# A change to a kernel

A Trainium2 kernel in raw Bass. Each change is traced through the code before it is run; then its result is given, and at the end why.

## The inputs

From the reference program:

~~~python
D_MODEL = 1024
BATCH = 1
SEQ = 512
DEPTH = 2
CHUNK = 64
HEAD_DIM = 64
NORM_EPS = 1e-6
D_RWKV = D_MODEL // 2
N_RWKV_HEADS = D_RWKV // HEAD_DIM
D_CONV = D_MODEL // 2
CONV_WIDTH = 31
LORA_DECAY = 64
LORA_ICLR = 64
LORA_GATE = 128
GN_EPS = 1e-5 * HEAD_DIM
CONV_LN_EPS = 1e-5
COLS_RWKV = 3 * D_RWKV + LORA_DECAY + LORA_ICLR + LORA_GATE
COLS_A = COLS_RWKV + 2 * D_CONV
N_FOX_HEADS = D_MODEL // HEAD_DIM
D_FOX = N_FOX_HEADS * HEAD_DIM
COLS_C = 4 * D_FOX + N_FOX_HEADS
Q_BLOCK = 128
D_FF = 2816
N_A_LAYERS = (DEPTH + 1) // 2
N_C_LAYERS = DEPTH // 2
GRID_W = 64
ROPE_THETA = 10000.0
EPS = 1e-6
MLA_HEADS = 6
MLA_NOPE = 64
MLA_ROPE = 32
MLA_V = 64
MLA_Q_RANK = 256
MLA_KV_RANK = 128
GQA_HEADS = 6
GQA_KV_HEADS = 2
GQA_DIM = 64
GMLP_GROUPS = 4
GMLP_DIM = 64
GMLP_CHUNK = 128
W_A = MLA_HEADS * MLA_V
W_B = GQA_HEADS * GQA_DIM
W_C = GMLP_GROUPS * GMLP_DIM
D_MIX = W_A + W_B + W_C
D_IN = 1568
MEM_TOKENS = 256
MEM_HEADS = 4
MEM_DIM = 128
CONV_W = 3
def setup_inputs(seed=0):
    out = dict(first_inputs(seed))
    for name, value in second_inputs(seed + 1).items():
        if name != "x":
            out[name + "_2"] = value
    return out
def setup_inputs(seed=0):
    import zlib
    import numpy as np
    out = dict(_drawn_inputs(seed))
    spreads = {}
    factors = {'a_lnx_g': 5.072,
     'c_q_norm_g': 7.198,
     'c_k_norm_g': 7.938,
     'mla_q_norm_2': 8.0,
     'gqa_q_norm_2': 8.0,
     'gqa_k_norm_2': 8.0,
     'gmlp_v_norm_2': 5.163,
     'gmlp_b_s_2': 5.412,
     'mem_x_norm_2': 8.0,
     'mem_kv_norm_2': 8.0,
     'ffn_conv_b_2': 8.0}
    for name, (base, spread) in spreads.items():
        noise = np.random.default_rng([zlib.crc32(name.encode()), seed]).standard_normal(out[name].shape)
        drawn = base * np.exp(spread * noise) if base else spread * noise
        out[name] = __import__('jax').numpy.asarray(drawn.astype(out[name].dtype))
    for name, factor in factors.items():
        out[name] = (out[name] * factor).astype(out[name].dtype)
    return out
~~~

## The kernel

This version passes the check below. Parts that the changes do not touch are left out, as marked.

~~~python
from contextlib import ExitStack
import numpy as np
import concourse.bass as bass
from concourse import mybir
ALU = mybir.AluOpType
ACT = mybir.ActivationFunctionType
AX = mybir.AxisListType
F32 = mybir.dt.float32
F32R = mybir.dt.float32r
P128 = 128
T = 512
TT = T // P128
# ... lines 13 to 15 left out
FT = FF // P128
# ... lines 17 to 55 left out
def build(nc, dram, out, phases, final=True):
    ctx = ExitStack()
    with ctx:
# ... lines 59 to 65 left out
        X = sb("X", [128, DT, T])
        HS = sb("HS", [128, 2 * DT, T])
        H, SC = HS[:, 0:DT, :], HS[:, DT:2 * DT, :]
        place["H"], place["SC"] = place["HS"], place["HS"] + 4 * DT * T
        HID = sb("HID", [128, FT, T])
# ... lines 71 to 73 left out
        WK = sb("WK", [128, 38, T])
        RS = sb("RS", [128, 2, T])
        VEC = sb("VEC", [128, NVEC])
        VH = sb("VH", [128, 96])
        OMU = sb("OMU", [128, 18])
        CON = sb("CON", [128, NCON])
        ST = sb("ST", [128, 3, 64])
        AS = sb("AS", [128, 4, 8])
        NRM = sb("NRM", [128, 2, TT])
        PST = sb("PST", [128, 2, TT])
        PS = ctx.enter_context(nc.psum_tensor("PS", [128, 8, 512], F32))
# ... lines 85 to 88 left out
        def S(name):
            if name not in sems:
                sems[name] = ctx.enter_context(nc.semaphore(name))
            return sems[name]
        def vec(name, i, n=1):
            o = VEC_OFF[name]
            return VEC[:, o + i:o + i + n] if isinstance(i, int) else VEC[:, bass.ds(i + o, n)]
        def con(name):
            return CON[:, CON_OFF[name]:CON_OFF[name] + dict(CON_SPEC)[name]]
        ident, ones, blk = con("ident"), con("ones"), con("blk")
# ... lines 99 to 103 left out
        for kind, idx in phases:
# ... lines 105 to 129 left out
        def panels(eng, where, body, start=0, count=None):
# ... lines 131 to 159 left out
        def split_lo(dve, slot, half, m):
            dve.wait_ge(S("w_hi"), m + 1)
            nc.vector.tensor_tensor(WLO[:, slot, :], RAW[:, slot, :], WHI[:, slot, :].bitcast(F32), ALU.subtract).then_inc(S("w_lo"), 1)
        def ahead(split, eng, p, s_):
            if isinstance(p.N, int) and p.N + s_ + 2 >= NT:
                return
            split(eng, p.nslot(s_), p.nhalf(s_) + 1, p.N + (s_ + 2))
# ... lines 167 to 171 left out
        def feature_hi(pe, p, s_, hi, ks, first, i=0, n=T, fresh=None):
# ... lines 173 to 187 left out
        def feature_piece(pe, p, s_, hi, lo, ks, first, last, i=0, n=T, fresh=None):
# ... lines 189 to 260 left out
        def token_piece(pe, p, s_, hi, lo, ks, cols, first, last, tiles=TT):
# ... lines 262 to 326 left out
        def early(pos):
            return pos > 0 and plan[pos - 1][0] in ("mixb", "mem", "ffnc")
        def late(pos):
# ... lines 330 to 386 left out
        def out_product(pe, kind, p, hi, lo, fresh, between=None):
# ... lines 388 to 525 left out
        def post_dve(dve, kind, where, m):
# ... lines 527 to 540 left out
            def add(k):
                dve.wait_ge(S("post_scaled"), DT * m + k + 1)
                nc.vector.tensor_tensor(X[:, k, :], X[:, k, :], F[:, k, :], ALU.add).then_inc(S("x_post"), 1)
# ... lines 544 to 569 left out
        def res_dve(dve, kind, where, after):
            for d in range(DT):
# ... lines 572 to 575 left out
                nc.vector.tensor_tensor(X[:, d, :], X[:, d, :], bank(p.slot), ALU.add).then_inc(S("panel_out"), 1)
# ... lines 577 to 579 left out
        def parts_act(act, made, at, n, hi0):
            for k in range(n):
                made(act, k)
                nc.scalar.activation(WK_R[:, hi0 + k, :], H[:, k, :], ACT.Copy).then_inc(S("mix_hi"), 1)
        def parts_dve(dve, at, n, hi0):
            for k in range(n):
                dve.wait_ge(S("mix_hi"), at + k + 1)
# ... lines 587 to 604 left out
        def ffn_act(act, n, b):
            apart = late(b["norm"])
            def one(p):
# ... lines 608 to 622 left out
                nc.scalar.activation(at_tile(WK_R, 8, p.e), at_tile(HID, 0, p.e), ACT.Copy).then_inc(S("hidden_hi"), 1)
# ... lines 624 to 644 left out
                nc.vector.tensor_tensor(up, bank(p.slot, 1), RS[:, 1, :], ALU.mult).then_inc(S("panel_out"), 1)
# ... lines 646 to 662 left out
        env = dict(nc=nc, S=S, X=X, H=H, HS=HS, SC=SC, HID=HID, WK=WK, WK_R=WK_R, SC_R=SC_R, H_LO=H_LO, HID_LO=HID_LO, XHI=XHI, RS=RS, VEC=VEC, VH=VH, OMU=OMU,
                   CON=CON, ST=ST, AS=AS, PS=PS, vec=vec, con=con, ident=ident, ones=ones, blk=blk, flat=flat,
                   panels=panels, load_pieces=load_pieces, pe_bank=pe_bank, bank=bank, eps=eps, dram=dram, group=group,
# ... lines 666 to 679 left out
        def _(sp):
            sp.dma_start(VEC[:], dram["vec"]).then_inc(S("vec_loaded"), 16)
            for i in range(DT // 2):
                sp.dma_start(X[:, 2 * i:2 * i + 2, :], dram["x"][:, 2 * i:2 * i + 2, :]).then_inc(S(f"x_loaded{i}"), 16)
# ... lines 684 to 696 left out
            else:
# ... lines 698 to 700 left out
                sp.dma_start(out, X[:]).then_inc(S("stored"), 16)
# ... lines 702 to 735 left out
        def _(dve):
            dve.wait_ge(S("vec_loaded"), 16)
            nc.vector.tensor_scalar(VH[:], vec("ng", 0, 96), 0.5, None, ALU.mult).then_inc(S("half_gains"), 1)
            nc.vector.tensor_scalar(OMU[:, 0:14], vec("mu", 0, 14), -1.0, 1.0, ALU.mult, ALU.add).then_inc(S("one_minus"), 1)
            nc.vector.tensor_scalar(OMU[:, 14:18], vec("k_a", 0, 4), -1.0, 1.0, ALU.mult, ALU.add).then_inc(S("one_minus"), 1)
# ... lines 741 to 799 left out
        self.P0, self.N0, self.e, self.P, self.N, self.half = P0, N0, e, P, N, half
# ... lines 801 to 807 left out
class Steps:
    def __init__(self, eng, sem, at=0):
        self.eng, self.sem, self.n = eng, sem, at
# ... lines 811 to 817 left out
def memory_attention(env, spec):
    S, PS, AS, nc, ident = env["S"], env["PS"], env["AS"], env["nc"], env["ident"]
    heads, n = spec["heads"], spec["keys"]
    N = heads * TT
# ... lines 822 to 840 stand in the diff
            pe.wait_ge(S("at_copied"), U + 1)
            if t == 0 and h >= 2:
                pe.wait_ge(S("mix_lo"), at + h - 1)
            for b in range(n // 128):
# ... lines 845 to 894 stand in the diff
    N = pairs * TT
    def unit(u):
        return u // TT, u % TT, keys(u % TT)
    def stat(i, U, n=2, j=0):
        o = 2 * (U % 4) + j
        return AS[:, i, o:o + n]
    SCORES, TURNED = spec.get("banks", ((2, 0), 4))
# ... lines 902 to 904 left out
    def scores(pe, U0, u):
        g, t, n = unit(u)
        U = U0 + u
        if u >= 2:
            pe.wait_ge(S("at_exp"), U - 1)
        products = spec["products"](g, t, n)
        for k, pair in enumerate(products):
            for i, (q, k_) in enumerate(pair):
                mm = pe.matmul(PS[:, score_banks(u).start + i, 0:n], q, k_, start=(k == 0), stop=(k == len(products) - 1))
        mm.then_inc(S("at_scores"), 1)
    def top(dve, U0, u):
        g, t, n = unit(u)
        U, banks = U0 + u, score_banks(u)
        dve.wait_ge(S("at_scores"), U + 1)
        if spec.get("causal") is not None:
            o = PS[:, banks, n - 128:n]
            nc.vector.tensor_tensor(o, o, spec["causal"].unsqueeze(1).to_broadcast([128, 2, 128]), ALU.add).then_inc(S("at_masked"), 1)
            dve.wait_ge(S("at_masked"), u + 1)
        nc.vector.reduce_max(stat(1, U), PS[:, banks, 0:n], AX.X, negate=True).then_inc(S("at_max"), 1)
    def exponential(act, U0, u):
        g, t, n = unit(u)
        U = U0 + u
        act.wait_ge(S("at_max"), U + 1)
        if u >= 4:
            act.wait_ge(S("at_turned"), U - 3)
        for i in range(2):
            e = nc.scalar.activation(spec["P"](u % 4, i)[:, 0:n], PS[:, score_banks(u).start + i, 0:n], ACT.Exp, bias=stat(1, U, 1, i),
                                     accum_out=stat(2, U, 1, i))
        e.then_inc(S("at_exp"), 1)
    def normalised(dve, U0, w):
        g, t, n = unit(w)
        dve.wait_ge(S("at_exp"), U0 + w + 1)
        nc.vector.reciprocal(stat(3, U0 + w), stat(2, U0 + w)).then_inc(S("at_recip"), 1)
        dve.wait_ge(S("at_recip"), U0 + w + 1)
        for i in range(2):
            p = spec["P"](w % 4, i)[:, 0:n]
            o = nc.vector.tensor_scalar(p, p, stat(3, U0 + w, 1, i), None, ALU.mult)
        o.then_inc(S("at_norm"), 1)
    def pe(pe, U0, norm0, out0, free=None, beside=None, released=None, begun=0):
        def turn(u):
            g, t, n = unit(u)
            U = U0 + u
            if u == 0 and free:
                pe.wait_ge(S("panel_out"), free)
            pe.wait_ge(S("at_norm"), norm0 + u + 1)
            if u >= 1:
                pe.wait_ge(S("at_copied"), U)
# ... lines 952 to 954 left out
            mm.then_inc(S("at_turned"), 1)
        def pv(u):
            g, t, n = unit(u)
            U = U0 + u
            pe.wait_ge(S("at_copied"), U + 1)
            if t == 0 and g >= 2:
                pe.wait_ge(S("at_out"), out0 + TT * (g - 1))
# ... lines 962 to 969 left out
        for u in range(begun, N + 4):
# ... lines 971 to 976 left out
            if beside:
                beside(u)
    def act(act, U0, out, beside=None, begun=0):
        for u in range(begun, N + 6):
            if 0 <= u - 3 < N:
                w = u - 3
                g, t, n = unit(w)
                act.wait_ge(S("at_turned"), U0 + w + 1)
                if w >= 2:
                    act.wait_ge(S("at_pv"), U0 + w - 1)
                nc.scalar.activation(spec["PT2"](w % 2)[:, :, 0:n], PS[:, TURNED:TURNED + 2, 0:n], ACT.Copy).then_inc(S("at_copied"), 1)
            if u < N:
                exponential(act, U0, u)
            if u >= 5 and (u - 5) % TT == TT - 1:
# ... lines 991 to 1001 stand in the diff
                dve.wait_ge(S("at_pv"), U0 + TT * (g + 1))
                if ready:
                    ready(g)
                spec["out"](g, PS[:, 6 + g % 2, :]).then_inc(S("at_out"), TT)
            if u >= 6 and (u - 6) % TT == TT - 1:
                if late:
                    late((u - 6) // TT)
            if beside:
                beside(u)
    return dict(pe=pe, act=act, dve=dve, n=N, scores=scores, top=top, exponential=exponential, normalised=normalised)
def turning(env, name, nf, src, rows=None, banks=(7, 3)):
    S, PS, ident = env["S"], env["PS"], env["ident"]
    rows = rows or (lambda f: 128)
    T_ = 4
    def pe(pe, at):
        for f in range(nf):
            if f >= 2:
                pe.wait_ge(S(name + "_placed"), at + f - 1)
            for t in range(T_):
                mm = pe.transpose(PS[0:rows(f), banks[f % 2], 128 * t:128 * t + 128], src(f, t), ident)
            mm.then_inc(S(name + "_turned"), 1)
    def reader(eng, at, put):
        for f in range(nf):
            eng.wait_ge(S(name + "_turned"), at + f + 1)
            put(f, PS[0:rows(f), banks[f % 2], :]).then_inc(S(name + "_placed"), 1)
    return pe, reader
def make_ffnc(env):
    S, PS, HID, SC, H, vec, nc = (env[k] for k in ("S", "PS", "HID", "SC", "H", "vec", "nc"))
    bank, panels = env["bank"], env["panels"]
# ... lines 1031 to 1035 left out
    def pe(pe, idx, n, b):
        g = env["group"](b, "ffnc", 0)
        panels(pe, g, lambda p: env["first_tiles"](pe, p, b["norm"], 2), 0, 1)
        panels(pe, g, lambda p: env["two_tiles"](pe, p), 1)
# ... lines 1040 to 1043 left out
    def act(act, idx, n, b):
        WK_R = env["WK_R"]
        def one(p, first=False, last=False):
            e = p.e
            for part in range(2):
                if part == 1 or first:
                    env["ahead"](env["split_hi"], act, p, part)
                if part == 0 and first:
                    env["norm_copy"](act, b["norm"], b["P"])
                if part == 0:
                    act.wait_ge(S("cgate_scaled"), e + (FT * n + 1))
                else:
                    act.wait_ge(S("panel_out"), p.P + 1)
                nc.scalar.activation(SC[:, 4 * p.slot + part, :], SC[:, 4 * p.slot + 2 + part, :], ACT.Identity,
                                     bias=vec("fcb", idx * 2 * FT + part * FT + e),
                                     scale=vec("fcw", (idx * 3 + 1) * 2 * FT + part * FT + e)).then_inc(S("centre_tap"), 1)
            act.wait_ge(S("conv_step"), e * 4 + (STEPS * n + 2))
            nc.scalar.activation(SC[:, 4 * p.slot, :], SC[:, 4 * p.slot, :], ACT.Silu).then_inc(S("csilu_done"), 1)
            if not last:
                env["ahead"](env["split_hi"], act, p, 2)
            act.wait_ge(S("hidden_made"), e + (FT * b["hidden"] + 1))
            nc.scalar.activation(at_tile(WK_R, 8, e), at_tile(HID, 0, e), ACT.Copy).then_inc(S("hidden_hi"), 1)
        ends_apart(act, env["group"](b, "ffnc", 0), one)
    def dve(dve, idx, n, b):
        WK_R, HID_LO = env["WK_R"], env["HID_LO"]
        def one(p, first=False, last=False):
            e = p.e
            for part in range(2):
                if part == 1 or first:
                    env["ahead"](env["split_lo"], dve, p, part)
                if part == 0 and first:
                    dve.wait_ge(S("norm_rs"), b["norm"] + 1)
                y, z = SC[:, 4 * p.slot + part, :], SC[:, 4 * p.slot + 2 + part, :]
                dve.wait_ge(S("piece_done"), p.N + (part + 1))
                scaled = nc.vector.tensor_tensor(z, bank(p.slot, part), env["RS"][:, 1, :], ALU.mult)
                if part == 0:
                    scaled.then_inc(S("cgate_scaled"), 1)
                    dve.wait_ge(S("cgate_scaled"), e + (FT * n + 1))
                else:
                    scaled.then_inc(S("panel_out"), 1)
                    dve.wait_ge(S("panel_out"), p.P + 1)
                dve.wait_ge(S("centre_tap"), e * 2 + (2 * FT * n + part + 1))
                for i, tap in enumerate((0, 2)):
                    o, s = (y[:, 1:T], z[:, 0:T - 1]) if tap == 0 else (y[:, 0:T - 1], z[:, 1:T])
                    nc.vector.scalar_tensor_tensor(out=o, in0=s, scalar=vec("fcw", (idx * 3 + tap) * 2 * FT + part * FT + e),
                                                   in1=o, op0=ALU.mult, op1=ALU.add).then_inc(S("conv_step"), 1)
                    dve.wait_ge(S("conv_step"), e * 4 + (STEPS * n + 2 * part + i + 1))
            dve.wait_ge(S("csilu_done"), e + (FT * n + 1))
            nc.vector.tensor_tensor(at_tile(HID, 0, e), SC[:, 4 * p.slot, :], SC[:, 4 * p.slot + 1, :], ALU.mult).then_inc(S("hidden_made"), 1)
            if not last:
                env["ahead"](env["split_lo"], dve, p, 2)
            dve.wait_ge(S("hidden_hi"), e + (FT * b["hidden"] + 1))
            nc.vector.tensor_tensor(at_tile(HID_LO, 0, e), at_tile(HID, 0, e), at_tile(WK_R, 8, e).bitcast(F32),
                                    ALU.subtract).then_inc(S("hidden_lo"), 1)
        ends_apart(dve, env["group"](b, "ffnc", 0), one)
    return dict(sp=sp, pe=pe, act=act, dve=dve)
def make_mem(env):
    S, PS, WK, nc, flat = (env[k] for k in ("S", "PS", "WK", "nc", "flat"))
# ... lines 1102 to 1109 left out
    att = memory_attention(env, dict(
        heads=NHM, keys=MEM,
        q=lambda h, t: qT[:, h, 128 * t:128 * t + 128], k=lambda h: kT[:, h, :], v=lambda h, b: V[:, b, 128 * h:128 * h + 128],
        P=lambda i: WK[:, 20 + i, :], PT=lambda i: WK[:, 24 + i, :], hi=lambda h: WK_R[:, HI0 + h, :], lo=lambda h: H_LO[:, h, :]))
# ... lines 1114 to 1118 left out
    def pool(pool, idx, n, b):
# ... lines 1120 to 1122 left out
        pool.wait_ge(S("norm_squares"), DT * (b["norm"] + 1))
        pool.dma_start(flat(WK, 16, 4 * T), env["kv_dram"][idx]).then_inc(S("mem_loaded"), 16)
    def pe(pe, idx, n, b):
# ... lines 1126 to 1152 stand in the diff
    return dict(sp=sp, pool=pool, pe=pe, act=act, dve=dve, hi0=HI0)
def make_mixc(env):
    S, PS, SC, HID, WK, H, ST, vec, nc, flat = (env[k] for k in ("S", "PS", "SC", "HID", "WK", "H", "ST", "vec", "nc", "flat"))
# ... lines 1156 to 1178 left out
    def out_hi(g):
        return nc.scalar.activation(WK_R[:, HI0 + g, :], H[:, g, :], ACT.Copy)
    def out_lo(eng, g):
        return eng.tensor_tensor(H_LO[:, g, :], H[:, g, :], WK_R[:, HI0 + g, :].bitcast(F32), ALU.subtract)
    att = pair_attention(env, dict(
        pairs=NF // 2, keys=lambda t: 128 * (t + 1), products=products, causal=con("causal"),
        v=lambda g, i, b: v_tok[:, b, HD * (2 * g + i):HD * (2 * g + i) + HD],
        P=lambda j, i: HID[:, 2 * j + i, :], PT=lambda j, i: WK[:, 32 + 2 * j + i, :], PT2=lambda j: WK[:, 32 + 2 * j:34 + 2 * j, :],
# ... lines 1187 to 1197 left out
        P = b["P"]
# ... lines 1199 to 1245 left out
    def act(act, idx, n, b):
        P = b["P"]
        ahead, hi = env["ahead"], env["split_hi"]
        for i, dst in enumerate((q_tok, k_tok, v_tok)):
# ... lines 1250 to 1261 left out
            if i == 2:
                act.wait_ge(S("fox_sums"), 2)
                nc.scalar.activation(flat_st(1), flat_st(0), ACT.Sqrt, bias=eps[:, 0:1], scale=1.0 / HD).then_inc(S("fox_root"), 1)
# ... lines 1265 to 1277 left out
        st.done(nc.scalar.activation(tmp, tmp, ACT.Exp, scale=-1.0))
        st.sig(nc.scalar.activation(tmp, tmp, ACT.Ln, bias=eps[:, 1:2]))
        def placed(fs):
            for f in fs:
                act.wait_ge(S("fox_turned"), f + 1)
                o, scale = (k_hi(f), vec("ckg", 0)) if f < DT else (q_hi[:, f - DT, :], qg)
                nc.scalar.activation(o, PS[:, TURN_BANKS[f % 4], :], ACT.Copy, scale=scale).then_inc(S("fox_hi"), 1)
        for i in range(4):
# ... lines 1286 to 1288 left out
            if i == 3:
                for u in range(2):
                    att["exponential"](act, b["unit"], u)
# ... lines 1292 to 1296 left out
            placed(TURNS[2 * i + 1])
            if i == 0:
                act.wait_ge(S("fox_cum"), 1)
# ... lines 1300 to 1311 stand in the diff
        att["act"](act, b["unit"], out_rounded, last_gates, begun=2)
    def flat_st(i):
        return SCST[:, i, :]
    SCST = env["sb"]("FOXST", [128, 2, 2 * TT * NF])
    def dve(dve, idx, n, b):
        st = Steps(dve, S("fox_dve"))
        st.done(nc.vector.tensor_scalar(qg, vec("cqg", 0), HD ** -0.5, None, ALU.mult))
        g = env["group"](b, "mixc", 0)
        tt, stt = nc.vector.tensor_tensor, nc.vector.scalar_tensor_tensor
        def split(p):
            for s_ in range(2):
                env["ahead"](env["split_lo"], dve, p, s_)
        def sums(i):
            dve.wait_ge(S("fox_squares"), i + 1)
            nc.vector.reduce_sum(SCST[:, 0, 64 * i:64 * i + 64].rearrange("p (t h) -> p t h", t=TT),
                                 tok(SC, 0).rearrange("p t (h c) -> p t h c", c=HD), AX.X).then_inc(S("fox_sums"), 1)
        def scaled(i, x):
            v = x.rearrange("p t (h c) -> p (t h) c", c=HD)
            r = SCST[:, 0, 64 * i:64 * i + 64].unsqueeze(2).to_broadcast([128, 64, HD])
            tt(v, v, r, ALU.mult).then_inc(S("fox_scaled"), 1)
# ... lines 1332 to 1346 left out
        nc.vector.tensor_scalar(logf, logf, vec("fb", 0), None, ALU.add).then_inc(S("panel_out"), 1)
# ... lines 1348 to 1353 left out
        for i in range(4):
            p = gate_panel(b, i)
            env["ahead"](env["split_lo"], dve, p, 0)
            if i == 0:
# ... lines 1358 to 1360 left out
                nc.vector.tensor_tensor_scan(cum, env["cones"], logf, 0.0, ALU.mult, ALU.add).then_inc(S("fox_cum"), 1)
# ... lines 1362 to 1372 left out
            for half in range(2):
                o = tt(gate[:, 2 * i + half, :], bank(p.slot, half), env["RS"][:, 1, :], ALU.mult)
            o.then_inc(S("panel_out"), 1)
            low(TURNS[2 * i + 1])
            if i == 0:
                dve.wait_ge(S("fox_act"), 7)
                for half in (slice(32, 64), slice(96, 128)):
                    st.sig(stt(out=cum_parts[half], in0=cum[0:32], scalar=-1.0, in1=cum_parts[0:32].bitcast(F32), op0=ALU.mult, op1=ALU.subtract))
        def out_rest(g):
            dve.wait_ge(S("mix_hi"), b["mix"] + g + 1)
            out_lo(nc.vector, g).then_inc(S("mix_lo"), 1)
        def gated(g):
            dve.wait_ge(S("fox_act"), 11 if g < 6 else 13)
# ... lines 1386 to 1392 stand in the diff
    WK_R, HID_LO, H_LO = env["WK_R"], env["HID_LO"], env["H_LO"]
    eps, con, ones, ident = env["eps"], env["con"], env["ones"], env["ident"]
    tt, ts, stt = nc.vector.tensor_tensor, nc.vector.tensor_scalar, nc.vector.scalar_tensor_tensor
# ... lines 1396 to 1405 left out
    U = WK[:, 10:12, :]
    uq = flat(WK, 12, 2 * 576).rearrange("p (k c) -> p k c", k=2)
    ukv, ws = flat(WK, 15, 768), flat(WK, 17, 512).rearrange("p (g c) -> p g c", g=4)
    bs = WK[:, 18, 0:256].rearrange("p (g c) -> p g c", g=2)
# ... lines 1410 to 1416 left out
    mixed = [HID[:, 21, :], RS[:, 0, :]]
# ... lines 1418 to 1438 left out
    def out(g, psum):
        if g >= 3:
            return ts(H[:, g - 3, :], psum, 1.0, None, ALU.mult)
# ... lines 1442 to 1451 stand in the diff
        return (KA if f < 10 else QA)[:, t, DQ * ((f - 4) % 6):DQ * ((f - 4) % 6) + DQ]
    def head_rows(f):
        return 128 if f < 4 else DQ
# ... lines 1455 to 1474 left out
    def pool(pool, idx, n, b):
# ... lines 1476 to 1480 left out
        for g in range(4):
            pool.dma_start(bs[64 * (g % 2):64 * (g % 2) + 64, g // 2, :],
                           dram["b_bs"][idx, g:g + 1, :].to_broadcast([64, 128])).then_inc(S("hyb_loaded"), 16)
        pool.dma_start(gains[:, 0:64], dram["b_qg"][idx:idx + 1, :].to_broadcast([128, 64])).then_inc(S("hyb_loaded"), 16)
        pool.dma_start(gains[:, 64:128], dram["b_kg"][idx:idx + 1, :].to_broadcast([128, 64])).then_inc(S("hyb_loaded"), 16)
        for j, (a, z) in enumerate(((0, 1), (0, 2), (3, 4))):
# ... lines 1487 to 1489 left out
            nc.gpsimd.tensor_tensor(SQO[:, a, :], SQO[:, a, :], SQO[:, z, :], ALU.add).then_inc(S("hyb_o_added"), 1)
    LOADS = 16 * 9
    G_ROPED, K_ROPED, Q_ROPED, STEPS = 11, 17, 24, 24
    def token_sums(pe, b_, src, first, last):
        for t in range(TT):
            mm = pe.matmul(PS[:, b_, 128 * t:128 * t + 128], src[:, 128 * t:128 * t + 128], ones,
                           start=(first and t == 0), stop=(last and t == TT - 1))
# ... lines 1497 to 1502 stand in the diff
            for s_, ks in enumerate(ZK):
                env["token_piece"](pe, p, s_, env["h_hi_t"], env["h_lo_t"], ks, ZP, s_ == 0, s_ == 2)
        g = env["group"](b, "mixb", 0)
        env["panels"](pe, g, lambda p: env["first_tokens"](pe, p, b["norm"], ZK, ZP), 0, 1)
        env["panels"](pe, g, one, 1)
        def latent(f, o):
            for t in range(TT):
                src = cq[:, t, 128 * f:128 * f + 128] if f < 2 else ckv[:, t, :]
                mm = pe.transpose(PS[:, o, 128 * t:128 * t + 128], src, ident)
# ... lines 1512 to 1523 left out
        def spatial(gp):
            for t in range(TT):
                for g in (2 * gp, 2 * gp + 1):
                    mm = pe.matmul(PS[64 * (g % 2):64 * (g % 2) + 64, A + gp, 128 * t:128 * t + 128], vv[:, t, 64 * g:64 * g + 64],
                                   ws[:, g, :], start=True, stop=True)
            mm.then_inc(S("spatial"), 1)
# ... lines 1530 to 1547 left out
        up_q(1, A + 2)
        pe.wait_ge(S("lat_placed"), 3 * n + 3)
        up_q(2, B + 2)
        env["feature_piece"](pe, u, 1, env["h_hi"], env["h_lo"], range(DT), True, True, 1)
        pe.wait_ge(S("mla_copied"), 8 * n + 1)
        up_q(3, B)
# ... lines 1554 to 1568 stand in the diff
        pe.wait_ge(S("hyb_dve"), STEPS * n + Q_ROPED)
        heads((10, 11))
# ... lines 1571 to 1576 stand in the diff
        def beside(u):
# ... lines 1578 to 1584 stand in the diff
            if g == 1:
# ... lines 1586 to 1592 stand in the diff
        token_sums(pe, 3, SQO[:, 5, :], False, True).then_inc(S("hyb_o_sums"), 1)
    ORDER = (6, 7, 3, 4, 5, 0, 1, 2)
    def out_pe(pe, where, n, b, hi, lo):
        first = [env["out_panel"](where, d) for d in range(2)]
        def high(j, d):
            p, k = first[d], ORDER[j]
            slot, w, o = p.nslot(0), slice(128 * k, 128 * k + 128), env["bank"](p.slot)
            pe.wait_ge(S("mix_hi"), b["mix"] + j + 1)
            pe.matmul(o, env["WHI"][:, slot, w], hi(k), start=(j == 0), stop=False)
            pe.matmul(o, env["WLO"][:, slot, w], hi(k), start=False, stop=False)
        def low(j, d):
            p, k = first[d], ORDER[j]
            pe.wait_ge(S("mix_lo"), b["mix"] + j + 1)
# ... lines 1606 to 1622 left out
        for d in range(2):
            low(DT - 1, d).then_inc(S("piece_done"), 1)
        for d in range(2, DT):
# ... lines 1626 to 1631 stand in the diff
        def evacuate(p):
            act.wait_ge(S("piece_done"), p.N + 3)
            for t in range(TT):
# ... lines 1635 to 1637 left out
        def root(a, z, m):
            nc.scalar.activation(MST[:, 1, a:z], MST[:, 0, a:z], ACT.Sqrt, bias=eps[:, 0:1], scale=1.0 / m).then_inc(S("hyb_roots"), 1)
        def latent(f):
            act.wait_ge(S("lat_turned"), 3 * n + f + 1)
            o = (A + 2, A + 3, B + 3)[f]
            copy(cqT[:, f, :] if f < 2 else ckvT, PS[:, o, :],
                 vec("mqn", 2 * idx + f) if f < 2 else vec("mkvn", idx)).then_inc(S("lat_placed"), 1)
# ... lines 1645 to 1678 left out
        for t, o in enumerate((B, A + 2, B + 2)):
            copied_q(t, o)
        st = Steps(act, S("hyb_act"), 2 * n)
# ... lines 1682 to 1684 left out
        st.done(nc.scalar.activation(U, U, ACT.Gelu_apprx_tanh))
        act.wait_ge(S("hyb_sums"), 4 * n + 4)
        root(8, 12, 256)
        copied_q(3, B)
# ... lines 1689 to 1695 stand in the diff
            if f == 14:
                act.wait_ge(S("gmlp_sum"), n + 1)
                nc.scalar.activation(MST[:, 1, 0:4], PS[:, A + 2, 0:T:128], ACT.Sqrt, bias=eps[:, 0:1],
# ... lines 1699 to 1701 left out
        def squared(g):
            act.wait_ge(*((S("at_out"), b["out"] + TT * (g + 1)) if g < NG - 1 else (S("at_pv"), b["unit"] + TT * NG)))
            nc.scalar.activation(SQO[:, g, :], PS[:, 6 + g % 2, :], ACT.Square).then_inc(S("hyb_o_squares"), 1)
        def beside(u):
            if u == 3:
                act.wait_ge(S("gmlp_normed"), 2 * (n + 1))
                for k in (6, 7):
# ... lines 1709 to 1715 stand in the diff
        for j in range(6):
# ... lines 1717 to 1722 stand in the diff
        ahead, rest = env["ahead"], env["split_lo"]
        r = MST[:, 0, :]
        def total(d, s):
            nc.vector.reduce_sum(d, s, AX.X).then_inc(S("hyb_sums"), 1)
        def recip(a, z):
            st.done(nc.vector.reciprocal(MST[:, 0, a:z], MST[:, 1, a:z]))
        def scaled(x, a, m):
            return tt(x, x, r[:, a:a + 4].unsqueeze(2).to_broadcast([128, TT, m]), ALU.mult)
        def rope(a, b_, cos, sin, oa, ob, shape):
            t1, t2, t3_, t4 = (x[:, 0:shape[1] * shape[2] * shape[3]].rearrange("p (t h n) -> p t h n", t=shape[1], h=shape[2]) for x in tmp)
            for o, x, y in ((t1, a, cos), (t2, b_, sin), (t3_, a, sin), (t4, b_, cos)):
                st.sig(tt(o, x, y.unsqueeze(2).to_broadcast(shape), ALU.mult))
# ... lines 1735 to 1741 left out
        pair = lambda x: x.rearrange("p t h (n two) -> p t h n two", two=2)
# ... lines 1743 to 1783 left out
        for i in range(2):
            dve.wait_ge(S("piece_done"), u[1] + i + 1)
            o = tt(U[:, i, :], PS[:, 4 * (u[0] % 2) + i, :], RS[:, 1, :], ALU.mult)
# ... lines 1787 to 1790 left out
        recip(8, 12)
        scaled(vv, 8, 256).then_inc(S("vv_scaled"), 1)
        dve.wait_ge(S("mla_copied"), 8 * n + 4)
# ... lines 1794 to 1814 stand in the diff
            if u == 1:
                dve.wait_ge(S("gmlp_spread"), n + 1)
                dve.wait_ge(S("gmlp_y"), 2 * (n + 1))
                for gp in range(2):
                    stt(out=H[:, 6 + gp, :], in0=U[:, gp, :], scalar=vec("on", DT * idx + 6 + gp), in1=PS[:, 7, :],
                        op0=ALU.mult, op1=ALU.mult).then_inc(S("gmlp_normed"), 1)
            if u in (14, 16):
                ahead(rest, dve, panel(b, 1, 0), (u - 14) // 2)
            if u == 4:
                for j, k in enumerate((6, 7)):
                    dve.wait_ge(S("mix_hi"), b["mix"] + j + 1)
                    tt(H_LO[:, k, :], H[:, k, :], WK_R[:, HI0 + k, :].bitcast(F32), ALU.subtract).then_inc(S("mix_lo"), 1)
# ... lines 1827 to 1833 stand in the diff
        for j in range(7):
            if j < 6:
                k = ORDER[2 + j]
                dve.wait_ge(S("hyb_o_spread"), 2 * n + 1 + j // 3)
                stt(out=H[:, k, :], in0=H[:, k, :], scalar=vec("on", DT * idx + k), in1=PS[:, 5 if j < 3 else 1, :],
                    op0=ALU.mult, op1=ALU.mult).then_inc(S("hyb_o_placed"), 1)
            if j >= 1:
                k = ORDER[1 + j]
                dve.wait_ge(S("mix_hi"), b["mix"] + j + 2)
                tt(H_LO[:, k, :], H[:, k, :], WK_R[:, HI0 + k, :].bitcast(F32), ALU.subtract).then_inc(S("mix_lo"), 1)
    return dict(sp=sp, pool=pool, pe=pe, act=act, dve=dve, hi0=HI0, out_pe=out_pe)
def make_mixa(env):
    S, PS, SC, HID, WK, H, RS, ST, vec, nc, flat = (env[k] for k in ("S", "PS", "SC", "HID", "WK", "H", "RS", "ST", "vec", "nc", "flat"))
    eps, con, ones, blk, ident, bank, OMU = (env[k] for k in ("eps", "con", "ones", "blk", "ident", "bank", "OMU"))
# ... lines 1848 to 1898 left out
    for at, count in FILL.items():
# ... lines 1900 to 1933 left out
    def pool(pool, idx, n, b):
# ... lines 1935 to 1943 left out
        pool.dma_start(flat(HID, 8, DT * MEM), env["memn_dram"][0]).then_inc(S("mem_loaded"), 16)
        for g in range(5):
            if g == 2:
                pool.wait_ge(S("inverse"), 1)
                pool.wait_ge(S("wy_done"), 4)
                pool.dma_start(flat(HID, 16, DT * MEM), env["memn_dram"][1]).then_inc(S("mem_loaded"), 16)
# ... lines 1950 to 1956 left out
    def pe(pe, idx, n, b):
        P = b["P"]
# ... lines 1959 to 1981 left out
        def kv_unit(u):
# ... lines 1983 to 1986 left out
            if u % 64 == 0:
                pe.wait_ge(S("mem_loaded"), 32 + 16 * l)
# ... lines 1989 to 2183 left out
        P = b["P"]
# ... lines 2185 to 2302 left out
    def dve(dve, idx, n, b):
        P = b["P"]
        ve = nc.vector
        tt, stt = ve.tensor_tensor, ve.scalar_tensor_tensor
# ... lines 2307 to 2472 left out
    return dict(sp=sp, pool=pool, pe=pe, act=act, dve=dve, hi0=HI0)
def makers():
    return dict(ffnc=make_ffnc, mem=make_mem, mixc=make_mixc, mixb=make_mixb, mixa=make_mixa)
# ... lines 2476 to 2563 left out
def kernel(**inputs):
# ... lines 2565 to 2568 left out
    dram = {n[3:]: nc.dram_tensor(n, a.shape, mybir.dt.from_np(a.dtype), kind="ExternalInput").ap()
# ... lines 2570 to 2577 left out
~~~

## The check

Each version is built for the chip and then run in the instruction-level simulator with its race detector on. The run must end, and the outputs must be finite and agree with the reference within bounds. A version can fail by a data race, a semaphore race, a deadlock, NaN or inf, wrong values, a read of memory that it has not written, or a refusal by the build. The simulator fills memory that was never written with NaN and refuses most reads of bytes that still belong to an earlier tile.

## Change 1, to the kernel above

~~~diff
--- before.py
+++ after.py
@@ -822,19 +822,40 @@
     P, PT = spec["P"], spec["PT"]
     def stat(i, U):
         return AS[:, i, U % 8:U % 8 + 1]
-    def pe(pe, U0, norm0, at):
-        def scores(u):
-            U = U0 + u
-            if u >= 3:
-                pe.wait_ge(S("at_exp"), U - 2)
-            pe.matmul(PS[:, u % 3, 0:n], spec["q"](u // TT, u % TT), spec["k"](u // TT), start=True, stop=True).then_inc(S("at_scores"), 1)
+    EARLY = 3
+    def scores(pe, U0, u):
+        U = U0 + u
+        if u >= 3:
+            pe.wait_ge(S("at_exp"), U - 2)
+        pe.matmul(PS[:, 1 + u % 3, 0:n], spec["q"](u // TT, u % TT), spec["k"](u // TT), start=True, stop=True).then_inc(S("at_scores"), 1)
+    def exponential(act, U0, u):
+        U = U0 + u
+        act.wait_ge(S("at_max"), U + 1)
+        if u >= 4:
+            act.wait_ge(S("at_turned"), U - 3)
+        nc.scalar.activation(P(u % 4)[:, 0:n], PS[:, 1 + u % 3, 0:n], ACT.Exp, bias=stat(1, U),
+                             accum_out=stat(2, U)).then_inc(S("at_exp"), 1)
+    def top(dve, U0, u):
+        U = U0 + u
+        dve.wait_ge(S("at_scores"), U + 1)
+        nc.vector.reduce_max(stat(1, U), PS[:, 1 + u % 3, 0:n], AX.X, negate=True).then_inc(S("at_max"), 1)
+    def normalised(dve, U0, w):
+        dve.wait_ge(S("at_exp"), U0 + w + 1)
+        nc.vector.reciprocal(stat(3, U0 + w), stat(2, U0 + w)).then_inc(S("at_recip"), 1)
+        dve.wait_ge(S("at_recip"), U0 + w + 1)
+        p = P(w % 4)[:, 0:n]
+        nc.vector.tensor_scalar(p, p, stat(3, U0 + w), None, ALU.mult).then_inc(S("at_norm"), 1)
+    def pe(pe, U0, norm0, at, projected):
+        turn_banks = (7, 4 * (projected % 2))
         def turn(u):
             U = U0 + u
             pe.wait_ge(S("at_norm"), norm0 + u + 1)
+            if u == 1:
+                pe.wait_ge(S("panel_out"), projected - 1)
             if u >= 2:
                 pe.wait_ge(S("at_copied"), U - 1)
             for b in range(n // 128):
-                mm = pe.transpose(PS[:, 3 + u % 2, 128 * b:128 * b + 128], P(u % 4)[:, 128 * b:128 * b + 128], ident)
+                mm = pe.transpose(PS[:, turn_banks[u % 2], 128 * b:128 * b + 128], P(u % 4)[:, 128 * b:128 * b + 128], ident)
             mm.then_inc(S("at_turned"), 1)
         def pv(u):
             h, t, U = u // TT, u % TT, U0 + u
@@ -845,50 +866,41 @@
                 mm = pe.matmul(PS[:, 5 + h % 2, 128 * t:128 * t + 128], spec["v"](h, b), PT(u % 3)[:, 128 * b:128 * b + 128],
                                start=(t == 0 and b == 0), stop=(t == TT - 1 and b == n // 128 - 1))
             mm.then_inc(S("at_pv"), 1)
-        for u in range(N + 4):
+        for u in range(EARLY, N + 4):
+            if u == N - TT:
+                pe.wait_ge(S("panel_out"), projected)
             if u < N:
-                scores(u)
+                scores(pe, U0, u)
             if 0 <= u - 3 < N:
                 turn(u - 3)
             if 0 <= u - 4 < N:
                 pv(u - 4)
-    def act(act, U0):
-        for u in range(N + 6):
+    def act(act, U0, projected):
+        turn_banks = (7, 4 * (projected % 2))
+        for u in range(EARLY, N + 6):
             if 0 <= u - 3 < N:
                 w = u - 3
                 act.wait_ge(S("at_turned"), U0 + w + 1)
                 if w >= 3:
                     act.wait_ge(S("at_pv"), U0 + w - 2)
-                nc.scalar.activation(PT(w % 3)[:, 0:n], PS[:, 3 + w % 2, 0:n], ACT.Copy).then_inc(S("at_copied"), 1)
+                nc.scalar.activation(PT(w % 3)[:, 0:n], PS[:, turn_banks[w % 2], 0:n], ACT.Copy).then_inc(S("at_copied"), 1)
             if u < N:
-                U = U0 + u
-                act.wait_ge(S("at_max"), U + 1)
-                if u >= 4:
-                    act.wait_ge(S("at_turned"), U - 3)
-                nc.scalar.activation(P(u % 4)[:, 0:n], PS[:, u % 3, 0:n], ACT.Exp, bias=stat(1, U),
-                                     accum_out=stat(2, U)).then_inc(S("at_exp"), 1)
+                exponential(act, U0, u)
             if u >= 5 and (u - 5) % TT == TT - 1:
                 h = (u - 5) // TT
                 act.wait_ge(S("at_pv"), U0 + TT * (h + 1))
                 nc.scalar.activation(spec["hi"](h), PS[:, 5 + h % 2, :], ACT.Copy).then_inc(S("mix_hi"), 1)
     def dve(dve, U0, at):
-        for u in range(N + 6):
+        for u in range(EARLY, N + 6):
             if u < N:
-                U = U0 + u
-                dve.wait_ge(S("at_scores"), U + 1)
-                nc.vector.reduce_max(stat(1, U), PS[:, u % 3, 0:n], AX.X, negate=True).then_inc(S("at_max"), 1)
-            if 0 <= u - 1 < N:
-                w = u - 1
-                dve.wait_ge(S("at_exp"), U0 + w + 1)
-                nc.vector.reciprocal(stat(3, U0 + w), stat(2, U0 + w)).then_inc(S("at_recip"), 1)
-                dve.wait_ge(S("at_recip"), U0 + w + 1)
-                p = P(w % 4)[:, 0:n]
-                nc.vector.tensor_scalar(p, p, stat(3, U0 + w), None, ALU.mult).then_inc(S("at_norm"), 1)
+                top(dve, U0, u)
+            if EARLY <= u - 1 < N:
+                normalised(dve, U0, u - 1)
             if u >= 5 and (u - 5) % TT == TT - 1:
                 h = (u - 5) // TT
                 dve.wait_ge(S("mix_hi"), at + h + 1)
                 nc.vector.tensor_tensor(spec["lo"](h), PS[:, 5 + h % 2, :], spec["hi"](h).bitcast(F32), ALU.subtract).then_inc(S("mix_lo"), 1)
-    return dict(pe=pe, act=act, dve=dve, n=N)
+    return dict(pe=pe, act=act, dve=dve, n=N, early=range(EARLY), scores=scores, exponential=exponential, top=top, normalised=normalised)
 def pair_attention(env, spec):
     S, PS, AS, nc, ident = env["S"], env["PS"], env["AS"], env["nc"], env["ident"]
     pairs, keys = spec["pairs"], spec["keys"]
@@ -991,11 +1003,11 @@
                 out((u - 5) // TT)
             if beside:
                 beside(u)
-    def dve(dve, U0, late=None, beside=None, ready=None, begun=0):
+    def dve(dve, U0, late=None, beside=None, ready=None, begun=0, finished=0):
         for u in range(begun, N + 7):
             if u < N:
                 top(dve, U0, u)
-            if 0 <= u - 1 < N and (u > begun or not begun):
+            if finished <= u - 1 < N:
                 normalised(dve, U0, u - 1)
             if u >= 5 and (u - 5) % TT == TT - 1:
                 g = (u - 5) // TT
@@ -1126,27 +1138,40 @@
         qk = env["group"](b, "mem", 0)
         def q_one(p):
             env["pe_bank"](pe, p)
+            if p.e == 3:
+                pe.wait_ge(S("mem_loaded"), 64 + 16 * n)
+                for u in att["early"]:
+                    att["scores"](pe, b["unit"], u)
             env["feature_piece"](pe, p, 0, env["h_hi"], env["h_lo"], range(DT), True, True)
         env["panels"](pe, qk, lambda p: env["first_tiles"](pe, p, b["norm"], 1), 0, 1)
         env["panels"](pe, qk, q_one, 1, 3)
-        pe.wait_ge(S("panel_out"), b["P"] + 4)
-        pe.wait_ge(S("mem_loaded"), 64 + 16 * n)
-        att["pe"](pe, b["unit"], b["pair"], b["mix"])
+        att["pe"](pe, b["unit"], b["pair"], b["mix"], b["P"] + 4)
     def act(act, idx, n, b):
         ahead, hi, qk = env["ahead"], env["split_hi"], env["group"](b, "mem", 0)
         env["panels"](act, qk, lambda p: ahead(hi, act, p, 0), 0, 1)
         env["norm_copy"](act, b["norm"], b["P"])
-        env["panels"](act, qk, lambda p: ahead(hi, act, p, 0), 1, 3)
-        att["act"](act, b["unit"])
+        env["panels"](act, qk, lambda p: ahead(hi, act, p, 0), 1, 2)
+        for u in att["early"]:
+            att["exponential"](act, b["unit"], u)
+        env["panels"](act, qk, lambda p: ahead(hi, act, p, 0), 3, 1)
+        att["act"](act, b["unit"], b["P"] + 4)
     def dve(dve, idx, n, b):
         qk = env["group"](b, "mem", 0)
         def q_one(p):
-            env["ahead"](env["split_lo"], dve, p, 0)
+            if p.e < 3:
+                env["ahead"](env["split_lo"], dve, p, 0)
+            else:
+                for u in att["early"]:
+                    att["top"](dve, b["unit"], u)
+                for u in att["early"]:
+                    att["normalised"](dve, b["unit"], u)
             if p.is_first():
                 dve.wait_ge(S("norm_rs"), b["norm"] + 1)
             dve.wait_ge(S("piece_done"), p.N + 1)
             nc.vector.scalar_tensor_tensor(out=at_tile(WK, 12, p.e), in0=bank(p.slot), scalar=128 ** -0.5, in1=env["RS"][:, 1, :],
                                            op0=ALU.mult, op1=ALU.mult).then_inc(S("panel_out"), 1)
+            if p.e == 3:
+                env["ahead"](env["split_lo"], dve, p, 0)
         env["panels"](dve, qk, q_one, 0, 1)
         env["panels"](dve, qk, q_one, 1, 3)
         att["dve"](dve, b["unit"], b["mix"])
@@ -1300,12 +1325,13 @@
                 for half in (slice(0, 32), slice(64, 96)):
                     st.sig(nc.scalar.activation(cum_parts[half], cum[0:32], ACT.Copy, scale=-1.0))
         def out_rounded(g):
-            act.wait_ge(S("at_out"), b["out"] + TT * (g + 1))
-            out_hi(g).then_inc(S("mix_hi"), 1)
+            for k in {6: (), 7: (6, 7)}.get(g, (g,)):
+                act.wait_ge(S("at_out"), b["out"] + TT * (k + 1))
+                out_hi(k).then_inc(S("mix_hi"), 1)
         def last_gates(u):
             if u == att["n"] - 4:
                 ahead(hi, act, gate_panel(b, 3), 1)
-            if u == att["n"] - 1:
+            if u == att["n"] + 2:
                 act.wait_ge(S("panel_out"), P + 17)
                 for f in (6, 7):
                     st.sig(nc.scalar.activation(gate[:, f, :], gate[:, f, :], ACT.Sigmoid))
@@ -1386,7 +1412,7 @@
         def second_weights(u):
             if u == att["n"] - 4:
                 env["ahead"](env["split_lo"], dve, gate_panel(b, 3), 1)
-        att["dve"](dve, b["unit"], out_rest, second_weights, gated, begun=2)
+        att["dve"](dve, b["unit"], out_rest, second_weights, gated, begun=2, finished=2)
     return dict(sp=sp, pe=pe, act=act, dve=dve, hi0=HI0)
 def make_mixb(env):
     S, PS, SC, HID, WK, H, RS, vec, nc, flat = (env[k] for k in ("S", "PS", "SC", "HID", "WK", "H", "RS", "vec", "nc", "flat"))
@@ -1442,10 +1468,10 @@
         for i, h in enumerate((g, g + 3)):
             o = ts(H[64 * (h % 2):64 * (h % 2) + 64, 3 + h // 2, :], psum[64 * i:64 * i + 64], 1.0, None, ALU.mult)
         return o
-    att = pair_attention(env, dict(
+    by_parity = [pair_attention(env, dict(
         pairs=NG, keys=lambda t: T, products=products, v=values,
         P=lambda j, i: SC[:, 2 * j + i, :], PT=lambda j, i: HID[:, 11 + 2 * j + i, :], PT2=lambda j: HID[:, 11 + 2 * j:13 + 2 * j, :],
-        out=out))
+        out=out, banks=((4 * parity, 2), 4 - 4 * parity))) for parity in range(2)]
     def head_src(f, t):
         if f < 4:
             return gq[:, t, 128 * f:128 * f + 128] if f < 3 else gk[:, t, :]
@@ -1497,6 +1523,7 @@
         return mm
     def pe(pe, idx, n, b):
         P = b["P"]
+        att = by_parity[P % 2]
         A, B = halves(b)
         def one(p):
             env["pe_bank"](pe, p)
@@ -1554,15 +1581,16 @@
         for t, o in enumerate((A + 2, B + 2, B, A + 2)):
             pe.wait_ge(S("mla_copied"), 8 * n + 2 + t)
             up_kv(t, o)
+            if t == 2:
+                pe.wait_ge(S("vv_scaled"), n + 1)
+                pe.wait_ge(S("panel_out"), P + 5)
+                spatial(0)
+                spatial(1)
         pe.wait_ge(S("hyb_dve"), STEPS * n + G_ROPED)
         pe.wait_ge(S("mla_copied"), 8 * n + 6)
         heads((0, 1))
         pe.wait_ge(S("mla_copied"), 8 * n + 7)
         heads((2, 3))
-        pe.wait_ge(S("vv_scaled"), n + 1)
-        pe.wait_ge(S("panel_out"), P + 5)
-        spatial(0)
-        spatial(1)
         pe.wait_ge(S("mla_copied"), 8 * n + 8)
         pe.wait_ge(S("hyb_dve"), STEPS * n + K_ROPED)
         heads(range(4, 10))
@@ -1571,6 +1599,8 @@
         pe.wait_ge(S("gmlp_squares"), 2 * (n + 1))
         token_sums(pe, A + 2, GSQ[:, 0, :], True, False)
         token_sums(pe, A + 2, GSQ[:, 1, :], False, True).then_inc(S("gmlp_sum"), 1)
+        pe.wait_ge(S("mixed_scaled"), 2 * (n + 1))
+        att["scores"](pe, b["unit"], 0)
         heads(range(12, 16))
         pe.wait_ge(S("heads_lo"), 16 * (n + 1))
         pe.wait_ge(S("gmlp_root"), n + 1)
@@ -1578,7 +1608,7 @@
             if u == 0:
                 pe.wait_ge(S("gmlp_recip"), n + 1)
                 env["token_spread"](pe, 7, MST[:, 0, 0:4]).then_inc(S("gmlp_spread"), 1)
-            if u == att["n"] + 1:
+            if u == att["n"] + 2:
                 pe.wait_ge(S("hyb_o_added"), 3 * n + 2)
                 token_sums(pe, 2, SQO[:, 0, :], True, True)
         def released(g):
@@ -1586,7 +1616,8 @@
                 pe.wait_ge(S("gmlp_normed"), 2 * (n + 1))
             if g >= 2:
                 pe.wait_ge(S("hyb_o_squares"), NG * n + g - 1)
-        att["pe"](pe, b["unit"], b["pair"], b["out"], None, beside, released)
+        beside(0)
+        att["pe"](pe, b["unit"], b["pair"], b["out"], None, beside, released, begun=1)
         pe.wait_ge(S("hyb_o_added"), 3 * n + 3)
         token_sums(pe, 3, SQO[:, 3, :], True, False)
         pe.wait_ge(S("hyb_o_squares"), NG * (n + 1))
@@ -1626,6 +1657,7 @@
             env["out_product"](pe, "mixb", env["out_panel"](where, d), hi, lo, None)
     def act(act, idx, n, b):
         P = b["P"]
+        att = by_parity[P % 2]
         A, B = halves(b)
         ahead, hi = env["ahead"], env["split_hi"]
         copy = lambda o, x, scale=1.0: nc.scalar.activation(o, x, ACT.Copy, scale=scale)
@@ -1689,7 +1721,7 @@
         for t, o in enumerate((A + 2, B + 2, B, A + 2)):
             copied_kv(t, o)
         for f in range(16):
-            if f == 10:
+            if f == 8:
                 act.wait_ge(S("gmlp_y"), 2 * (n + 1))
                 for k in range(2):
                     nc.scalar.activation(GSQ[:, k, :], U[:, k, :], ACT.Square).then_inc(S("gmlp_squares"), 1)
@@ -1709,7 +1741,8 @@
                     copy(WK_R[:, HI0 + k, :], H[:, k, :]).then_inc(S("mix_hi"), 1)
             if u in (13, 15):
                 ahead(hi, act, panel(b, 1, 0), (u - 13) // 2)
-        att["act"](act, b["unit"], squared, beside)
+        att["exponential"](act, b["unit"], 0)
+        att["act"](act, b["unit"], squared, beside, begun=1)
         act.wait_ge(S("hyb_o_sums"), n + 1)
         nc.scalar.activation(MST[:, 1, 44:52].rearrange("p (i t) -> p i t", i=2), PS[:, 2:4, 0:T:128], ACT.Sqrt, bias=eps[:, 0:1],
                              scale=1.0 / 384).then_inc(S("hyb_o_root"), 1)
@@ -1717,6 +1750,7 @@
             act.wait_ge(S("hyb_o_placed"), 6 * n + j + 1)
             copy(WK_R[:, HI0 + ORDER[2 + j], :], H[:, ORDER[2 + j], :]).then_inc(S("mix_hi"), 1)
     def dve(dve, idx, n, b):
+        att = by_parity[b["P"] % 2]
         A, B = halves(b)
         st = Steps(dve, S("hyb_dve"), STEPS * n)
         at0 = st.n
@@ -1794,21 +1828,22 @@
         rope(q2[:, :, :, :, 0], q2[:, :, :, :, 1], table("cosa", 16), table("sina", 16), q2[:, :, :, :, 0], q2[:, :, :, :, 1],
              [128, TT, NQ, 16])
         assert st.n - at0 == Q_ROPED
+        for gp in range(2):
+            dve.wait_ge(S("spatial"), 2 * n + gp + 1)
+            stt(out=mixed[gp].rearrange("p (t c) -> p t c", t=TT), in0=PS[:, A + gp, :].rearrange("p (t c) -> p t c", t=TT),
+                scalar=vec("vn", 2 * idx + gp), in1=bs[:, gp, :].unsqueeze(1).to_broadcast([128, TT, 128]),
+                op0=ALU.mult, op1=ALU.add).then_inc(S("mixed_scaled"), 1)
+        dve.wait_ge(S("mixed_scaled"), 2 * (n + 1))
+        dve.wait_ge(S("hyb_act"), 2 * (n + 1))
+        for gp in range(2):
+            tt(U[:, gp, :], U[:, gp, :], mixed[gp], ALU.mult).then_inc(S("gmlp_y"), 1)
         for f in range(16):
-            if f == 6:
-                for gp in range(2):
-                    dve.wait_ge(S("spatial"), 2 * n + gp + 1)
-                    stt(out=mixed[gp].rearrange("p (t c) -> p t c", t=TT), in0=PS[:, A + gp, :].rearrange("p (t c) -> p t c", t=TT),
-                        scalar=vec("vn", 2 * idx + gp), in1=bs[:, gp, :].unsqueeze(1).to_broadcast([128, TT, 128]),
-                        op0=ALU.mult, op1=ALU.add).then_inc(S("mixed_scaled"), 1)
-                dve.wait_ge(S("mixed_scaled"), 2 * (n + 1))
-                dve.wait_ge(S("hyb_act"), 2 * (n + 1))
-                for gp in range(2):
-                    tt(U[:, gp, :], U[:, gp, :], mixed[gp], ALU.mult).then_inc(S("gmlp_y"), 1)
             dve.wait_ge(S("heads_hi"), 16 * n + f + 1)
             z = PS[0:head_rows(f), head_bank(b, f), :]
             stt(out=head_lo(f), in0=z, scalar=head_scale(f), in1=head_hi(f).bitcast(F32), op0=ALU.mult,
                 op1=ALU.subtract).then_inc(S("heads_lo"), 1)
+            if f == 12:
+                att["top"](dve, b["unit"], 0)
         dve.wait_ge(S("gmlp_root"), n + 1)
         nc.vector.reciprocal(MST[:, 0, 0:4], MST[:, 1, 0:4]).then_inc(S("gmlp_recip"), 1)
         def beside(u):
@@ -1827,7 +1862,7 @@
         def ready(g):
             if g == NG - 1:
                 dve.wait_ge(S("hyb_o_squares"), NG * (n + 1))
-        att["dve"](dve, b["unit"], None, beside, ready)
+        att["dve"](dve, b["unit"], None, beside, ready, begun=1)
         dve.wait_ge(S("hyb_o_root"), n + 1)
         nc.vector.reciprocal(MST[:, 0, 44:52], MST[:, 1, 44:52]).then_inc(S("hyb_o_recip"), 1)
         dve.wait_ge(S("at_out"), b["out"] + att["n"])
~~~

### Trace

1. Hunks in order.
 - memory_attention: scores/exponential/top/normalised become functions; score banks 0..2 become 1..3; turn banks 3/4 become (7, 4*(projected%2)); EARLY=3; the engine loops begin at 3.
 - pair_attention dve: the test `u > begun or not begun` becomes `finished <= u - 1`.
 - make_mem: three units run beside projection panel 3; the `panel_out` wait is split up; the last split_lo moves behind the panel's evacuation.
 - mixc: out_rounded delays g=6 to g=7; the last sigmoids move from u=n-1 to u=n+2; finished=2.
 - mixb: two attentions chosen by P%2 with banks ((4*parity,2), 4-4*parity); spatial moves up before up_kv(3); gmlp squares go from f==10 to f==8; mixed/gmlp_y move before the head loop; scores(0)/top(0)/exponential(0) are pulled forward; begun=1; one token_sums goes from N+1 to N+2.

2. Memory turn banks. Let bP = b["P"]; projected = bP+4. Panels e=0..3 carry numbers bP+e and `bank(p.slot)`; other code pairs the slot with `4 * (u[0] % 2)`, so single-piece panels use bank 0 or 4. Bank 4*(projected%2) = 4*(bP%2) belongs to panels 0 and 2, and panel 2 is evacuated at panel_out = bP+3 = projected-1. turn(1) is the first user of that bank and waits `panel_out, projected - 1`. turn(0) uses bank 7, which no projection panel's product touches. Panel 3 sits in the other of 0/4, untouched by scores (1..3), turns and PV (5, 6). The banks are disjoint.

3. Are the q tiles ready for each score? Units 0..2 are head 0, issued after `pe_bank(pe, p)` of panel 3. That body is left out; the bank is shared with panel 1, so bank reuse needs panel_out >= bP+2, which also covers head 0. Units 4..7 (head 1) need bP+2, the same value. Unit 8 (head 2) needs bP+3: turn(1) at u=4 waited for it. Unit 12 = N-TT waits `panel_out, projected`. Each head is covered.

4. Does the early part deadlock? PE at e==3 waits mem_loaded, which the pool engine raises after norm_squares and its DMA, then issues scores 0..2 with no at_exp wait. DVE at e==3 does top 0..2 (at_scores), then normalised 0..2 (at_exp). ACT after the e=1,2 `ahead` calls does exponentials 0..2 (at_max); since u<4 there is no at_turned wait. PE's panel 3 product uses weight piece p.N, split two pieces earlier at e=1, so it needs nothing from the delayed splits. The delayed split_lo waits w_hi from ACT's panel 3 `ahead`, issued right after its exponentials. No cycle appears.

5. Steady part. PE u=3: scores(3) waits at_exp U0+1, met; turn(0) waits at_norm, met. ACT u=3: copy of w=0, then exponential(3) after DVE top(3). DVE u=3: `EARLY <= 2` is false, so unit 2 is not normalised twice; u=4 normalises 3. A middle trip, u=8: scores(8) in bank 3 waits at_exp U0+6, so unit 5, the last in bank 3, has been read. Last: turn(15) in 4*(bP%2); pv(15) waits at_copied U0+16, so the bank is read before PE goes on to the output product. All counts agree.

6. `if p.e == 3` inside `panels(pe, qk, q_one, 1, 3)`: is p.e a Python integer there? Elsewhere `isinstance(p.N, int)` shows a panel number can be a register. The body of panels (lines 131 to 159) is left out; if three panels ran as a hardware loop, this comparison would not select panel 3. The printed lines do not settle it; it remains a risk.

7. pair_attention dve. mixc: the old condition with begun=2 gave u>=3; the new one, 2 <= u-1, gives u>=3: identical. mixb: begun=1, finished=0: at u=1, top(1) and normalised(0). Unit 0 is normalised exactly once.

8. mixc tail, N=32. DVE at u=32 does normalised(31), then gated(6) waits fox_act 13, now raised by ACT at u=34. Can ACT get there? At u=32..34 it copies w=29..31; these need at_turned up to 32 (at_norm 32 is done before the DVE block) and at_pv up to 30. pv(28) needs at_out of group 5, given at DVE u=28 with fox_act 11. So ACT reaches 34. DVE u=33: out_rest(6) waits mix_hi +7, raised by ACT at u=36 for k=6, needing only at_out of group 6 (DVE u=32). DVE then goes to u=36 for group 7, and ACT's k=7 follows. It ends, and order 6 then 7 is kept.

9. mixb banks. U panel: `PS[:, 4 * (u[0] % 2) + i, :]`, and spatial into A+gp waits panel_out P+5, which fits A = 4*(P%2). Scores for even u take A, A+1; odd take 2,3; turned takes B, B+1; PV takes 6,7. scores(0) in A, A+1 waits `mixed_scaled, 2 * (n + 1)`, i.e. DVE has read spatial there. Head banks: heads((0,1)) wait mla_copied 6 (B+2 pair) and heads((2,3)) wait 7 (B pair); gmlp sums go to A+2 directly after heads((10,11)), so the printed waits fit heads in the four B banks. head_bank itself is left out. Then scores(0) shares no bank with heads 12..15. Scores(1) and turn(0) come after `heads_lo, 16 * (n + 1)` and `gmlp_root`.

10. Operands of scores(0). Pair 0 takes gqa heads from f=0 and k from f=3. gmlp_squares now follows heads_hi 0..7 on ACT, and the Trainium skill's tensor page describes ACT and DVE queues as strict FIFO. heads_lo 0..3 is implied if heads(10,11) reuse four banks; the wait inside heads is left out.

11. Deadlock in mixb? PE's spatial at t==2 waits vv_scaled, which DVE raises after recip(8,12), needing ACT root(8,12), issued before copied_q(3), which PE already waited on (mla_copied 8n+4). DVE's mixed block waits spatial, issued before heads, and hyb_act, raised by the time of the Gelu. ACT at f==8 waits gmlp_y, raised before DVE's head loop. top(0) at f==12 waits scores(0), issued before head 12. Free of cycles.

12. Does exponential(0) write SC[0], SC[1] over live transposes? ACT issues it after its loop has seen all 16 head transposes finish, and it waited gmlp_sum at f==14. No reader on PE remains.

13. token_sums bank 2. Now odd units use 2,3, so unit 23 is last; at u=N+2=26 turn(23) waits at_norm of 24 units, after its exp. The move to N+2 is what this needs.

14. Earlier writes of mixed (HID 21, RS 0) and GSQ: formerly after heads_lo 5 and heads_hi 9. Do these alias head sources still being transposed? RS 0 does not, since RS is its own tensor. HID 21 and GSQ layouts lie in left-out lines 1396 to 1416; no printed line shows an overlap. This remains the second risk.

15. Weighing: every printed count and bank closes. The riskiest new access is scores(0) of mixb into A, A+1 among the heads, closed by the `mixed_scaled` wait. Left open are the type of p.e and the aliases of HID 21 and GSQ; a race there would be the likeliest failure. The forecast is that the version will pass.

Verdict before the run: it passes the check (chance of passing: 70 in 100).

### Result

The version passed the check. It also gave the right result on a Trainium2 chip.

## Why change 1 passed

A near version deadlocked:

~~~text
DeadlockException: Deadlock detected!
simulate(): machine quiescent with 41 timeline(s) still parked — deadlock:
  core 0 I-1321: parked on SemWait { wait: SyncWait { sync_type: semaphore, id: 134, ant_name: Some("at_pv"), wait_mode: sem_ge_imm, wait_value: Some(32), wait_reg: None }, receive_overhead_ns: 8 }
  core 0 I-16561: parked on SemWait { wait: SyncWait { sync_type: semaphore, id: 192, ant_name: Some("at_copied"), wait_mode: sem_ge_imm, wait_value: Some(31), wait_reg: None }, receive_overhead_ns: 29 }
[cut]
~~~

From that version to this one:

~~~diff
--- before.py
+++ after.py
@@ -1326,6 +1326,7 @@
                     st.sig(nc.scalar.activation(cum_parts[half], cum[0:32], ACT.Copy, scale=-1.0))
         def out_rounded(g):
-            act.wait_ge(S("at_out"), b["out"] + TT * (g + 1))
-            out_hi(g).then_inc(S("mix_hi"), 1)
+            for k in {6: (), 7: (6, 7)}.get(g, (g,)):
+                act.wait_ge(S("at_out"), b["out"] + TT * (k + 1))
+                out_hi(k).then_inc(S("mix_hi"), 1)
         def last_gates(u):
             if u == att["n"] - 4:
~~~

The easiest place to break was the mixc tail, with N = 32. On DVE, `gated(6)` runs at u=32, before group 6's `at_out` increment, and waits `fox_act` 13. ACT brings up the last sigmoids in `last_gates`, now at `u == att["n"] + 2`, u=34. ACT also calls `out_rounded(6)` at u=32.

The near version waited `at_out` there, so ACT could not reach u=34: ACT waits on DVE, DVE on ACT. The line that prevents this is `for k in {6: (), 7: (6, 7)}.get(g, (g,)):`. At g=6 it does nothing; at u=36 it handles 6, then 7. DVE's `out_rest(6)` at u=33 waits `mix_hi`, but ACT needs only `at_out` of group 6, given at u=32, so it closes.

The message fits: ACT copies w=29 at u=32, its thirtieth, then sticks, so a wait for `at_copied` 31 starves if the unit base is 0. That this is PE, and who waits `at_pv` 32, is likely or unknown; the `at_out` and `fox_act` waits fall in the cut part or are not shown. In the kernel before the change, the sigmoids at `u == att["n"] - 1`, u=31, came before `out_rounded(6)`.

The deciding rule comes from the code: an engine may not wait on work that waits for its own later instruction. The pass and the correct chip run are both reported.

The trace in hindsight. The forecast was right. Step 8 decided it: it set `gated(6)` at u=32 against the sigmoids at u=34 and closed the loop with the deferred k=6, which is exactly what the near version lacks. Step 15 named `scores(0)` of mixb as the riskiest access, whereas the near run points to the mixc tail; step 8 had already closed that. Steps 6, 9, 10, 13 and 14 leaned on left-out lines: the panels body, `halves` and `head_bank`, waits inside heads, the pair loop on PE, and the HID 21 and GSQ layout. The pass settles for this run the doubt on `p.e == 3` and shows no fault from the aliases of HID 21 and GSQ.

To carry over. When a change moves a signalling instruction to a later trip of one engine's loop, list every wait that engine makes in the trips it now passes first, and check that none needs work which waits for that signal.
